# A change to a kernel

A Trainium2 kernel in raw Bass. Each change is traced through the code before it is run; then its result is given, and at the end why.

## The inputs

From the reference program:

~~~python
D_MODEL = 1024
BATCH = 1
SEQ = 256
DEPTH = 2
GRID_W = 64
N_BRANCH = 4
BRANCH_W = 256
HEAD_DIM = 64
ATT_HEADS = 4
ATT_KV_HEADS = 2
ATT_BLOCK = 128
ROPE_THETA = 10000.0
QK_EPS = 1e-6
RW_HEADS = 4
RW_DECAY_LORA = 64
RW_A_LORA = 64
RW_G_LORA = 128
RW_GN_EPS = 64e-5
RW_SIZES = (BRANCH_W, BRANCH_W, BRANCH_W, RW_DECAY_LORA, RW_DECAY_LORA, RW_A_LORA, RW_G_LORA)
RW_COLS = sum(RW_SIZES)
S5_GROUP = 16
S5_GROUPS = BRANCH_W // S5_GROUP
S5_STATE = 64
ML_HEADS = 4
ML_CHUNK = 64
ML_CONV_W = 5
IN_SIZES = (ATT_HEADS * HEAD_DIM, ATT_KV_HEADS * HEAD_DIM, ATT_KV_HEADS * HEAD_DIM, RW_COLS, BRANCH_W,
            2 * BRANCH_W, BRANCH_W, 2 * ML_HEADS, 2 * ML_HEADS, BRANCH_W)
IN_COLS = sum(IN_SIZES)
D_FF = 2816
N_EXPERTS = 8
TOP_K = 2
D_FF_EXPERT = 3584
N_DENSE = (DEPTH + 1) // 2
N_MOE = DEPTH // 2
ALPHA = (2 * DEPTH) ** 0.25
BETA = (8 * DEPTH) ** -0.25
LN_EPS = 1e-5
kernel_name = 'hybrid_gated_parallel_encoder'
~~~

The reference program's inputs, by name, type and shape:

~~~text
x: float32 [1, 256, 1024]
w_in: float32 [2, 1024, 2896]
b_in: float32 [2, 2896]
att_gq: float32 [2, 64]
att_gk: float32 [2, 64]
rw_mix: float32 [2, 2, 1088]
rw_w0: float32 [2, 2, 256]
rw_w2: float32 [2, 2, 64, 256]
rw_a0: float32 [2, 256]
rw_a2: float32 [2, 64, 256]
rw_g2: float32 [2, 128, 256]
rw_kk: float32 [2, 256]
rw_ka: float32 [2, 256]
rw_rk: float32 [2, 4, 64]
rw_ln_g: float32 [2, 256]
rw_ln_b: float32 [2, 256]
s5_lam_re: float32 [2, 2, 16, 64]
s5_lam_im: float32 [2, 2, 16, 64]
s5_log_dt: float32 [2, 2, 16]
s5_b_re: float32 [2, 16, 64, 16]
s5_b_im: float32 [2, 16, 64, 16]
s5_c_re: float32 [2, 2, 16, 16, 64]
s5_c_im: float32 [2, 2, 16, 16, 64]
s5_d: float32 [2, 256]
s5_glu_w: float32 [2, 256, 256]
s5_glu_b: float32 [2, 256]
ml_conv_w: float32 [2, 5, 512]
ml_conv_b: float32 [2, 512]
ml_ib: float32 [2, 2, 4]
ml_fb: float32 [2, 2, 4]
w_gate: float32 [2, 4, 1024, 1024]
b_gate: float32 [2, 4, 1024]
w_branch: float32 [2, 4, 256, 1024]
w_out: float32 [2, 1024, 1024]
ln1_g: float32 [2, 1024]
ln1_b: float32 [2, 1024]
ffn_w1: float32 [1, 1024, 2816]
ffn_w3: float32 [1, 1024, 2816]
ffn_w2: float32 [1, 2816, 1024]
moe_router: float32 [1, 1024, 8]
moe_w1: float32 [1, 8, 1024, 3584]
moe_w3: float32 [1, 8, 1024, 3584]
moe_w2: float32 [1, 8, 3584, 1024]
ln2_g: float32 [2, 1024]
ln2_b: float32 [2, 1024]
~~~

## The kernel

This version passes the check below. Parts that the changes do not touch are left out, as marked.

~~~python
from contextlib import ExitStack
import numpy as np
import concourse.bass as bass
from concourse import mybir
from concourse.alu_op_type import AluOpType as ALU
F32 = mybir.dt.float32
I32 = mybir.dt.int32
U32 = mybir.dt.uint32
ACT = mybir.ActivationFunctionType
AX = mybir.AxisListType.X
P = 128
T = 256
TT = T // P
D = 1024
KT = D // P
DEPTH = 2
# ... lines 17 to 25 left out
ALPHA = (2 * DEPTH) ** 0.25
# ... lines 27 to 31 left out
RING = 4
EX_RING = 7
UNIT = 3 * KT * P
PITCH = T + 4
NTILE = 23
(U0, Q0, K0, V0, R0, RK0, RV0, WD, GL, AIF, MQ0, MV0, MO0) = (0, 2, 4, 5, 6, 8, 10, 12, 13, 14, 15, 19, 21)
# ... lines 38 to 43 stand in the diff
BRANCHES = [br for br, k in MERGE_UNITS if k == 4]
EX_STEPS = DFE // P
STRIP = 64
# ... lines 47 to 49 left out
PV = {}
# ... lines 51 to 55 left out
PM = {}
for _name, _n in [("a2", W), ("g2", W), ("w2", W), ("bre", 2 * P), ("bim", 2 * P), ("cre", 512), ("cim", 512),
                  ("glu", 2 * W), ("router", KT * NE)]:
    PM[_name] = (sum(n for _, n in PM.values()), _n)
NPM = sum(n for _, n in PM.values())
CO = {}
# ... lines 62 to 68 stand in the diff
def constants():
    c = np.zeros((P, NCO), np.float32)
    def put(name, a):
        at, n = CO[name]
        c[:, at:at + n] = np.asarray(a, np.float32).reshape(P, n)
# ... lines 74 to 95 left out
    for d in range(2):
        for lev in range(6):
            s = 1 << lev
            pair = j // (2 * s) == i // (2 * s)
# ... lines 100 to 111 left out
    put("tie", np.broadcast_to([1e6] + [NE - 1 - e for e in range(1, NE)], (P, NE)))
    put("places", np.broadcast_to(np.concatenate([k * np.array(PLACES) for k in (1, 2, 3)]), (P, 3 * NE)))
    put("turn", np.broadcast_to(TURN, (P, NE)))
# ... lines 115 to 121 stand in the diff
    shape = list(a.shape)
    shape[axis] = n
    return a.to_broadcast(shape)
def encoder(nc, A):
    with ExitStack() as ctx:
# ... lines 127 to 130 left out
        banks = [ctx.enter_context(nc.psum_tensor(f"bank{i}", [P, 512], F32)) for i in range(8)]
        RB = 6
        ring = sb("ring", [P, RING, UNIT])
        x_tok = sb("x_tok", [P, TT, D])
        xT = sb("xT", [P, KT, T])
# ... lines 136 to 149 left out
        arena = sb("arena", [P, ARENA])
        def area(at, *shape):
            n = int(np.prod(shape))
            assert at + n <= ARENA, (at, shape)
            v = arena[:, at:at + n]
            if len(shape) == 1:
                return v
            names = "abcde"[:len(shape)]
            return v.rearrange(f"p ({' '.join(names)}) -> p {' '.join(names)}", **dict(zip(names, shape)))
        def C(name, k=0, n=None):
            at, m = CO[name]
            return cst[:, at + k:at + (m if n is None else k + n)]
        def V(name, k=0, n=1):
            at, _ = PV[name]
            return pv[:, at + k:at + k + n]
        def M(name, k=0, n=None):
            at, m = PM[name]
# ... lines 167 to 169 left out
        S = {n: sem(n) for n in (
# ... lines 171 to 174 left out
            "rw_sq", "rw_ss", "rw_bonus", "rw_V", "rw_cum", "rw_exp", "rw_feat", "rw_tok", "rw_M", "rw_CT", "rw_P",
            "rw_X", "rw_XT", "rw_Z", "rw_U", "rw_Y", "rw_S", "rw_yc", "rw_ysq", "rw_rs", "rw_done",
            "s5_par", "s5_mag", "s5_c", "s5_bu", "s5_rn", "s5_fr", "s5_cos", "s5_sin", "s5_prod", "s5_read", "s5_poly", "s5_th", "s5_g",
# ... lines 178 to 184 stand in the diff
            "ys_ready", "yT_turned", "ys_lo", "ys_hi",
            "z_filled", "z_init", "z_added", "selw_turned", "y_part", "xs_staged", "xg_gathered",
            "xg_moved", "part_filled")}
        slot_loaded = [sem(f"slot{i}_loaded") for i in range(RING)]
        extra_loaded = [sem(f"extra{i}_loaded") for i in range(EX_RING - RING)]
        issued = {}
        def inc(ins, name):
            issued[name] = issued.get(name, 0) + 1
            return ins.then_inc(S[name], 1)
        def stepper(eng, own):
            def step(ins, name=None, hold=True):
                name = name or own
                inc(ins, name)
                if hold:
                    eng.wait_ge(S[name], issued[name])
            return step
        units = {}
        stream = []
        def slot(u):
            return ring[:, u % RING, :]
        def add_unit(key, src, shape):
            u = len(stream)
            n = int(np.prod(shape))
            names = "abc"[:len(shape)]
            dst = slot(u)[:, 0:n].rearrange(f"p ({' '.join(names)}) -> p {' '.join(names)}",
                                            **dict(zip(names, shape)))
            units[key] = u
            stream.append((key, src, dst))
        first_ff = {}
        for L in range(DEPTH):
            for k, (j, n) in enumerate(IN_UNITS):
                add_unit(("in", L, k), A["w_in"][L, j:j + n].rearrange("n p c -> p n c"), (n, D))
            for br, k in MERGE_UNITS:
# ... lines 218 to 220 left out
                else:
                    add_unit(("branch", L, br), A["w_branch"][L, br], (2, D))
            for k in range(4):
                add_unit(("out", L, k), A["w_out"][L, k], (2, D))
# ... lines 225 to 231 stand in the diff
            u = units[key]
            pe.wait_ge(slot_loaded[u % RING], 16 * slot_uses(u))
            return stream[u][2]
        jobs, job_at = [], {}
        unfilled, filled_at = [], {}
        unit_end = {}
        used_before = {}
# ... lines 239 to 295 left out
        def sums_done(L, br, k):
            return 16 * L + 4 * BRANCHES.index(br) + k + 1
        extra = [area(UNIT * k, UNIT) for k in range(EX_RING - RING)]
# ... lines 299 to 304 stand in the diff
        sel, selw, selwT = area(15396, TT, CAP), area(18640, TT, P), area(15780, T)
        ro = area(16036, 40, 16)
        logitsT = area(16800, T)
        CAPP = 96
        yT = area(17100, 2, KT, CAPP)
# ... lines 310 to 317 stand in the diff
            elif kt % 2 == 0 and tt:
                name, value = ("xT_ready", 4 * (call - 1) + 3) if kt < 4 else ("xT_ready_dve", 2 * (call - 1) + 1)
                eng.wait_ge(S[name], value + kt % 4 // 2)
# ... lines 321 to 328 stand in the diff
        HIDDEN_BANK, HIDDEN_LAST = (0, 1, 0, 1, 0, 1, 4), (3, 3, 2, 2, 2, 2, 7)
        ACTIVE_H = ff_h.rearrange("p a b -> p (a b)")[:, 0:EX_RING * CAP].rearrange("p (a b) -> p a b", a=EX_RING)
# ... lines 331 to 340 left out
        def _(pe):
            releases = {}
            def open_bank(name, release, count=None, bank=None):
                n = len(jobs)
                releases[release] = count or releases.get(release, 0) + 1
                if bank is None:
                    if n >= RB:
                        pe.wait_ge(S[jobs[n - RB][0]], jobs[n - RB][1])
# ... lines 349 to 360 left out
            def unit_ends(key, name):
                unit_end[units[key]] = (name, issued[name])
# ... lines 363 to 378 left out
            def project_first(tt, kts):
                w = unit_wait(pe, ("in", 1, 0))
                if tt == 0 and kts[0] == 0:
                    open_bank(("in", 1, 0), "p_ready", bank=6)
                for kt in kts:
                    wait_xT(pe, 2, tt, kt)
                    for j in range(2):
                        last = mm(banks[6][:, j * T + tt * P:j * T + (tt + 1) * P], w[:, j, kt * P:(kt + 1) * P],
                                  xT[:, kt, tt * P:(tt + 1) * P], start=(tt == kt == j == 0), stop=(kt == KT - 1),
                                  skip_group_check=True)
# ... lines 389 to 391 left out
            def hidden_first(tt, kts):
                u0 = first_ff[0]
                for i in range(2):
                    if tt == 0 and kts[0] == 0:
                        pe.wait_ge(slot_loaded[i], 16 * slot_uses(u0 + i))
                    for g in range(2):
                        for kt in kts:
                            if i == g == 0:
                                wait_xT(pe, 1, tt, kt)
                            last = mm(banks[6 + i][:, g * T + tt * P:g * T + (tt + 1) * P],
                                      ring[:, i, (g * KT + kt) * P:(g * KT + kt + 1) * P],
# ... lines 403 to 409 stand in the diff
                for kt in kts:
                    wait_xT(pe, 3, tt, kt)
                    for c in range(0, P, STRIP):
                        o = tt * P + c
                        last = mm(banks[6][c:c + STRIP, tt * NE:(tt + 1) * NE], xT[:, kt, o:o + STRIP],
                                  M("router", kt * NE, NE), start=(tt == kt == 0), stop=(kt == KT - 1),
# ... lines 416 to 427 stand in the diff
                for k, (j0, n) in list(enumerate(IN_UNITS))[L:]:
                    if j:
                        w = unit_wait(pe, ("in", L, k))
# ... lines 431 to 433 left out
                    for i in range(n):
                        if j == 1:
                            unit_wait(pe, ("in", L, k))
# ... lines 437 to 667 left out
            def s5_read(L, n):
                d, half = n // 2, n % 2
# ... lines 670 to 672 left out
                for k in range(4):
                    for i in range(4):
                        col = (0, 1, 2, 2)[k]
                        last = mm(banks[6 + half][32 * i:32 * i + 32, 0:T],
                                  s5_cc[:, col, (d * S5T + half * 4 + i) * 32:(d * S5T + half * 4 + i + 1) * 32],
                                  s5_pr[k][:, i, :], start=(d == 0 and k == 0), stop=(d == 1 and k == 3),
                                  skip_group_check=True)
# ... lines 680 to 760 left out
            def branch(L, br, quarters, halves=(0, 1), bank=None):
                w = unit_wait(pe, ("branch", L, br))
# ... lines 763 to 780 left out
            def out_projection(L):
                b = [banks[job_at["out", L, k]] for k in range(4)]
                for u in range(4):
                    w = unit_wait(pe, ("out", L, u))
                    pe.wait_ge(S["mg_done"], 4 * L + u + 1)
# ... lines 786 to 788 left out
                    for c, k in order:
                        kt = 2 * u + c
                        last = mm(b[k][:, :], merged[:, kt, (k // 2) * P:(k // 2 + 1) * P],
                                  w[:, c, (k % 2) * 512:(k % 2 + 1) * 512], start=False, stop=(kt == KT - 1),
                                  skip_group_check=True)
                        if kt == KT - 1:
                            fill(last)
                    if u < 3:
                        inc(last, "unit_used")
                    unit_ends(("out", L, u), "unit_used" if u < 3 else "bank_filled")
# ... lines 799 to 838 stand in the diff
                z_start(range(0, 2))
                pe.wait_ge(S["ro_done"], 1)
                b = open_bank(("rank",), "dve_freed", bank=7)
# ... lines 842 to 847 left out
            def z_start(parts):
                for k in parts:
                    residual(banks[2 + k], k // 2, k % 2, False).then_inc(S["z_filled"], 1)
            def experts():
# ... lines 852 to 869 left out
                def block(it, at, n):
                    loads = pe.snap(at * 16)
                    steps = pe.snap(at * EX_RING)
                    def hidden(s):
                        sem_, before = ex_loaded[s]
                        pe.wait_ge(sem_, loads + 16 * (before + 1))
                        pe.wait_ge(S["h_ready"], steps + (h0 + s - HIDDEN_LAST[s] + 1))
                        strips(ex_slot[s], xg, banks[HIDDEN_BANK[s]], n)
                    def down(s):
                        pe.wait_ge(S["h_ready"], steps + (h0 + s + 1))
                        for dt in range(KT):
                            for c in range(0, P, STRIP):
                                o = 2 * D + dt * P + c
                                last = mm(banks[2 + dt // 4][c:c + STRIP, dt % 4 * CAP:dt % 4 * CAP + n],
                                          ex_slot[s][:, o:o + STRIP], ACTIVE_H[:, s, 0:n],
                                          start=(s == 0 and dt % 4 == 0), stop=(s == EX_RING - 1),
                                          skip_group_check=True)
                        last.then_inc(S["unit_used"], 1)
# ... lines 888 to 949 left out
            def strips(w, rhs, bank, n):
                for g in range(2):
                    for kt in range(KT):
                        for c in range(0, P, STRIP):
                            at = (g * KT + kt) * P + c
# ... lines 955 to 985 left out
        def flat(a):
            return a.rearrange("p a b -> p (a b)")
        @block.scalar
        def _(act):
# ... lines 990 to 1048 left out
            def s5_tables(L, part):
                q = lambda k: s5_q[:, k, :]
                if part == 0:
                    act.wait_ge(S["s5_par"], 3 * L + 1)
                    step(f(q(1), V("ldt", 0, 16), ACT.Exp), "s5_mag")
                if part == 1:
                    act.wait_ge(S["s5_par"], 3 * L + 2)
                    step(f(q(5), q(2), ACT.Exp), "s5_mag")
                    act.wait_ge(S["s5_par"], 3 * L + 3)
                    step(f(q(9), q(8), ACT.Sin, scale=3.14159250), "s5_mag")
                    step(f(q(11), q(8), ACT.Abs), None)
                    step(f(q(10), q(11), ACT.Sin, scale=-3.14159250, bias=HALFPI), "s5_mag")
# ... lines 1061 to 1206 left out
            def norm(k, scale):
                f(small[:, 60:61], C("ones", 0, 1), ACT.Sqrt)
                for tt in range(TT):
                    if tt and k < 3:
                        read_xT(k + 1, ((0, 0, (0, 1)),))
                    act.wait_ge(S["ln_sum"], TT * k + tt + 1)
# ... lines 1213 to 1216 left out
            def gate_hidden(s, i, n, bank, first=False, before=0):
                act.wait_ge(S["h_filled"], before + (s + 1))
                if not first:
# ... lines 1220 to 1234 stand in the diff
                for k, kt in enumerate(kts):
                    f(xg[:, kt, :], banks[bank][:, k * CAP:(k + 1) * CAP], ACT.Identity, scale=ln_cols[:, 2, 0, kt:kt + 1],
                      bias=ln_cols[:, 2, 1, kt:kt + 1]).then_inc(S["xg_ready"], 1)
# ... lines 1238 to 1244 left out
                with act.Fori(0, passes) as ps:
                    for e in range(NE):
                        it = act.snap(ps * NE + e)
                        steps = act.snap(it * EX_STEPS)
                        at = act.snap(it * BLOCKS)
                        for s in range(EX_STEPS):
                            b = s // EX_RING
                            if s % EX_RING == 0:
                                if b or e:
                                    act.wait_ge(S["xg_gathered"], at + b)
# ... lines 1255 to 1259 left out
                nc.scalar.copy(ys[0:CAP, 0:512], banks[0][0:CAP, :]).then_inc(S["ys_lo"], 1)
            act.dma_start(pv[:, :], A["pv"][0]).then_inc(S["pv_loaded"], 16)
            act.dma_start(cst[:, 0:EARLY], A["cst"][:, 0:EARLY]).then_inc(S["early_loaded"], 16)
            act.wait_ge(S["x_hi_loaded"], 16)
            act.dma_start(pm[:, :], A["pm"][0]).then_inc(S["pm_loaded"], 16)
# ... lines 1265 to 1286 left out
        def _(dve):
# ... lines 1288 to 1330 left out
            def s5_tables(L, part):
# ... lines 1332 to 1569 left out
            def s5(L):
                q = lambda k: s5_q[:, k, :]
                s5_fraction(L, 0)
                for n in range(4):
                    cos, sin = s5_cos[n % 2], s5_sin[n % 2]
                    d, half = n // 2, n % 2
# ... lines 1576 to 1621 left out
            def mlstm(L):
# ... lines 1623 to 1636 left out
                def weights(h):
                    dve.wait_ge(S["ml_E"], 4 * L + h + 1)
                    dve.wait_ge(S["ml_S"], 4 * L + h + 1)
                    pair = lambda a: a.rearrange("p a b c -> p a (b c)")
# ... lines 1641 to 1677 left out
            def products(L, br, quarters):
                for k in quarters:
                    b = bank_of(dve, ("br", L, br, k))
                    dve.wait_ge(S["mg_gate"], gates_done(L, br, k))
                    dst = flat(merged[:, 2 * k:2 * k + 2, :])
                    t = mg_t if br else mg_t0
                    step(stt(dst if br == 2 else t, gate_chunk(br, k), 1.0, b[:, :], ALU.add, ALU.mult), "mg_sum")
# ... lines 1685 to 1701 stand in the diff
                            o = slice(hf * 512, (hf + 1) * 512)
                            step(stt(x_tok[:, tt, o], sums(tt, hf), ln_mv[:, tt, 0:1], ln_gb[:, 0, o], ALU.subtract,
                                     ALU.mult), hold=hf == 1)
                    dve.wait_ge(S["ln_sd"], TT * k + tt + 1)
                    step(nc.vector.reciprocal(ln_rstd[:, tt:tt + 1], ln_rstd[:, tt:tt + 1]))
                    for hf in range(2):
                        o = slice(hf * 512, (hf + 1) * 512)
                        if k == 3:
                            step(stt(x_tok[:, tt, o], x_tok[:, tt, o], ln_rstd[:, tt:tt + 1], ln_gb[:, 1, o], ALU.mult,
                                     ALU.add), "ln_done", hold=False)
# ... lines 1712 to 1735 stand in the diff
                b = bank_of(dve, ("logits",))
                step(cp(R(1), b[:, 0:16]), "dve_freed")
                for tt in range(TT):
# ... lines 1739 to 1769 left out
            counts, key, place = ro[:, 11, 0:NE], ro[:, 28, 0:NE], ro[:, 28, NE:2 * NE]
# ... lines 1771 to 1804 left out
            def experts():
# ... lines 1806 to 1817 left out
                def expert(it, e):
                    steps = dve.snap(it * EX_STEPS)
                    at = dve.snap(it * BLOCKS)
                    y = yT[:, e % 2, :, :]
                    for s in range(EX_STEPS):
                        b, i = s // EX_RING, s % EX_RING
                        bank = banks[HIDDEN_BANK[i]]
# ... lines 1825 to 1867 left out
                for n, (bank, kts) in enumerate(FIRST_GATHERS[0:2]):
                    dve.wait_ge(S["xg_filled"], n + 1)
                    for k, kt in enumerate(kts):
                        normed(xg, kt, banks[bank][:, k * CAP:(k + 1) * CAP]).then_inc(S["xg_ready"], 1)
                dve.wait_ge(S["xg_ready"], KT)
# ... lines 1873 to 1879 left out
                with dve.Fori(0, passes) as ps:
                    for e in range(NE):
                        expert(dve.snap(ps * NE + e), e)
                    ts(rank9, rank9, PASS, None, ALU.subtract).then_inc(S["rank_moved"], 1)
# ... lines 1884 to 1887 left out
                cp(ys[0:CAP, 512:D], banks[1][0:CAP, :]).then_inc(S["ys_hi"], 1)
# ... lines 1889 to 1895 left out
            for L in range(DEPTH):
# ... lines 1897 to 1901 left out
                norm(2 * L, lambda tt, hf: bank_of(dve, ("out", L, 2 * tt + hf))[:, :], 0.5, "ln_z")
                if L == 0:
                    dve.wait_ge(S["ln_cols_loaded"], 16)
# ... lines 1905 to 1911 stand in the diff
                    router()
                    experts()
                    norm(3, final_sums, 1.0)
        @block.sync
        def _(sp):
            def load(u, end=None):
                _, src, dst = stream[u]
                if u >= RING:
                    name, value = unit_end[u - RING]
                    sp.wait_ge(S[name], value)
                sp.dma_start(dst, src).then_inc(slot_loaded[u % RING], 16)
            first = stream[0][2]
            sp.dma_start(xT[:, 0:4, :], A["xT"][:, 0:4, :]).then_inc(S["x_lo_loaded"], 16)
# ... lines 1925 to 1942 stand in the diff
                if s >= len(extra):
                    name, value = unit_end[first_ff[1] + s - len(extra) - RING]
                    sp.wait_ge(S[name], value)
                sp.dma_start(ex_slot[s], A["moe"][0, s]).then_inc(ex_loaded[s][0], 16)
            def expert_unit(steps, s, src):
                sp.wait_ge(S["unit_used"], steps + (used_before["experts"] + s - EX_RING + 1))
                sp.dma_start(ex_slot[s % EX_RING], src).then_inc(ex_loaded[s % EX_RING][0], 16)
            all_units = A["moe"].rearrange("e s p c -> (e s) p c")
            def one_pass(ps):
                for s in range(EX_RING, EX_STEPS):
                    expert_unit(ps * (NE * EX_STEPS), s, A["moe"][0, s])
                for e in range(1, NE):
                    unit = sp.value_load(ex_id[0:1, e:e + 1], min_val=0, max_val=NE - 1) * EX_STEPS
                    with sp.Fori(0, BLOCKS) as b:
                        steps = sp.snap((ps * NE + e) * EX_STEPS + b * EX_RING)
                        for i in range(EX_RING):
                            sp.wait_ge(S["unit_used"], steps + (used_before["experts"] + i - EX_RING + 1))
# ... lines 1960 to 1962 left out
            sp.wait_ge(S["passes_ready"], 1)
            sp.wait_ge(S["ids_ready"], 1)
# ... lines 1965 to 1971 left out
            for n in range(2 * TT):
                tt, o = n // 2, slice((n % 2) * 512, (n % 2 + 1) * 512)
                sp.wait_ge(S["ln_done"], n + 1)
                sp.dma_start(A["out"][tt * P:(tt + 1) * P, o], x_tok[:, tt, o]).then_inc(S["stored"], 16)
            sp.wait_ge(S["stored"], 16 * 2 * TT)
        @block.gpsimd
        def _(pool):
            nc.gpsimd.memset(proj[:, :, 0:2], 0.0)
            nc.gpsimd.memset(proj[:, :, 2 + T:PITCH], 0.0).then_inc(S["pads_zeroed"], 1)
            pool.dma_start(ln_cols[:, :, :, :], A["ln_cols"]).then_inc(S["ln_cols_loaded"], 16)
            pool.wait_ge(S["ml_done"], 1)
            pool.dma_start(pv[:, :], A["pv"][1]).then_inc(S["pv2_loaded"], 16)
            pool.dma_start(pm[:, :], A["pm"][1]).then_inc(S["pm2_loaded"], 16)
            pool.wait_ge(S["mg_done"], 4)
# ... lines 1986 to 1988 left out
            pool.dma_start(ln_gb[:, :, :], A["ln"].partition_broadcast(P)).then_inc(S["lnp_loaded"], 16)
# ... lines 1990 to 2008 left out
def tables(a):
    f = np.float32
    cols = in_columns()
    flat = cols.reshape(-1)
# ... lines 2013 to 2025 left out
    out["w_out"] = a["w_out"].reshape(DEPTH, 4, 2, P, D).transpose(0, 1, 3, 2, 4)
    def mlp(w1, w3, w2):
# ... lines 2028 to 2034 stand in the diff
                               for n in ("ln1", "ln2")]).transpose(3, 0, 1, 2)
    out["xT"] = a["x"][0].T.reshape(KT, P, T).transpose(1, 0, 2)
# ... lines 2037 to 2039 left out
    for L in range(DEPTH):
        def put(name, x, table=pv, at=PV):
            o, n = at[name]
            table[L, :, o:o + n] = x
# ... lines 2044 to 2056 left out
        for name, key in (("a0", "rw_a0"), ("kk", "rw_kk"), ("ka", "rw_ka"), ("rk", "rw_rk"), ("lng", "rw_ln_g"),
                          ("lnb", "rw_ln_b"), ("s5d", "s5_d"), ("glub", "s5_glu_b"), ("lre", "s5_lam_re"),
                          ("lim", "s5_lam_im"), ("convb", "ml_conv_b"), ("bgate", "b_gate")):
# ... lines 2060 to 2073 left out
        for name, key in (("bre", "s5_b_re"), ("bim", "s5_b_im")):
# ... lines 2075 to 2080 left out
        for name, key in (("cre", "s5_c_re"), ("cim", "s5_c_im")):
# ... lines 2082 to 2092 left out
def kernel(**inputs):
# ... lines 2094 to 2097 left out
    A, arrays = {}, {}
    for name, a in data.items():
        arrays[f"in_{name}"] = a
        A[name] = nc.dram_tensor(f"in_{name}", a.shape, mybir.dt.from_np(a.dtype), kind="ExternalInput").ap()
    A["out"] = nc.dram_tensor("out_x", (T, D), F32, kind="ExternalOutput").ap()
# ... lines 2103 to 2105 left out
~~~

## The check

Each version is built for the chip and then run in the instruction-level simulator with its race detector on. The run must end, and the outputs must be finite and agree with the reference within bounds. A version can fail by a data race, a semaphore race, a deadlock, NaN or inf, wrong values, a read of memory that it has not written, or a refusal by the build. The simulator fills memory that was never written with NaN and refuses most reads of bytes that still belong to an earlier tile. The race detector takes semaphore waits and drains, with what follows from them, as order. Queue order serves between TensorE's matmuls and transposes, except in the row-tile case below; on another engine it does not order a compute instruction's write after an earlier compute instruction's read, whatever the distance. It also counts as data races, when nothing orders them, two engines on one PSUM bank and 32-partition quadrant, reads included; two matmuls from different row tiles of one tiling mode into one bank and quadrant; and two Pool instructions in which different Q7 cores both read or both write the same 16 partitions, the cores being counted from each operand's start partition. A wait on an engine's compute instruction covers its earlier compute instructions. Most reads of SBUF or PSUM bytes last written under another tensor's name are refused, padding included.

## Change 1, to the kernel above

~~~diff
--- before.py
+++ after.py
@@ -38,6 +38,7 @@
 ROW_I, ROW_F = 64, 96
 IN_UNITS = [(0, 2)] + [(j, 3) for j in range(2, NTILE, 3)]
 FF_STEPS = DFF // P
+FF_PAIRS = FF_STEPS // 2
 MERGE_UNITS = [(2, 0), (2, 1), (2, 2), (2, 3), (2, 4), (0, 0), (0, 1), (0, 2), (0, 3), (1, 0), (1, 1), (1, 2), (1, 3),
                (0, 4), (3, 0), (1, 4), (3, 1), (3, 2), (3, 3), (3, 4)]
 GATES = [u for u in MERGE_UNITS if u[1] < 4]
@@ -62,7 +63,7 @@
 for _name, _n in [("trow", T), ("eps", 8), ("ones", P), ("ident", P), ("mean64", P), ("sum64", P), ("rot", P), ("cos", T), ("sin", T), ("cmask", 4 * CH),
                   ("lmask", 12 * CH), ("reset", T), ("win", 2 * 3 * P), ("before", P),
                   ("cap", CAP), ("eye64", CH), ("e8", NE), ("tie", NE), ("places", 3 * NE), ("skip", NE), ("turn", NE),
-                  ("resid", 2 * P)]:
+                  ("resid", 3 * P)]:
     CO[_name] = (sum(n for _, n in CO.values()), _n)
 NCO = sum(n for _, n in CO.values())
 EARLY = CO["ident"][0]
@@ -115,7 +116,7 @@
     put("skip", np.broadcast_to(PASS - np.array(PLACES), (P, NE)))
     put("e8", np.broadcast_to(np.arange(NE), (P, NE)))
     put("eps", np.broadcast_to([1e-6, 64e-5, 1e-5, np.pi / 2, 1.0, 4e-5, MAGIC, -MAGIC], (P, 8)))
-    put("resid", np.concatenate([ALPHA * np.eye(P), 2 * ALPHA * np.eye(P)], 1))
+    put("resid", np.concatenate([ALPHA * np.eye(P), 2 * ALPHA * np.eye(P), -ALPHA * np.eye(P)], 1))
     return c
 def bc(ap, axis, n):
     a = ap.unsqueeze(axis)
@@ -178,7 +179,8 @@
             "s5_glu", "s5_done",
             "ml_conv", "ml_tanh", "ml_qk", "ml_f", "ml_ln", "ml_rows", "ml_col", "ml_v", "ml_S", "ml_D", "ml_E",
             "ml_W", "ml_em", "ml_h", "ml_done", "ml_o", "ml_stored", "ml_G",
-            "mg_gate", "mg_sum", "mg_done", "ln_sum", "ln_sd", "ln_z", "ln_z2", "ln_done", "dn_half", "h_filled", "h_silu",
+            "x_sums", "up_first", "up_copied", "dn_copied", "up_sums", "up_freed", "gate_summed", "dn_sums", "dn_part",
+            "mg_gate", "mg_sum", "mg_done", "ln_sum", "ln_sd", "ln_z", "ln_z2", "ln_done", "h_filled", "h_silu",
             "h_ready", "y_lo", "y_hi",
             "ro_done", "ro_diff", "ro_exp", "sel_ready", "xg_filled", "xg_ready", "sc_filled",
             "wT_ready", "passes_ready", "ids_ready", "rank_moved",
@@ -225,7 +227,9 @@
             first_ff[L] = len(stream)
             if L == 0:
                 for s in range(FF_STEPS):
-                    add_unit(("ff", s), A["ffn"][s].unsqueeze(1), (1, UNIT))
+                    add_unit(("ff", s), A["ffn_up"][s].unsqueeze(1), (1, 2 * D))
+                for p in range(FF_PAIRS):
+                    add_unit(("down", p), A["ffn_down"][p], (2, D))
         def slot_uses(u):
             return u // RING + 1
         def unit_wait(pe, key):
@@ -299,6 +303,12 @@
         ln_gb = area(9216, 2, D)
         ln_bs, ln_mv, ln_rstd = area(11264, TT, 2, 6), area(11288, TT, 2), area(11292, TT)
         ff_sl, ff_h = area(11300, 2, T), area(11812, 4, T)
+        up_sum = [area(9216, 4, 512), area(12836, 4, 512)]
+        x_sum, h_all = area(7168, 4, 4, P), area(1536, FF_STEPS, T)
+        h_sum = area(0, 2, 4, P)
+        up_mix = area(14884, 8, P)
+        dn_sum = area(7168, 4, 512)
+        dn_mix = [area(9216 + 512 * k, 512) for k in range(4)]
         xg, xg_next = area(12836, KT, CAP), area(13604, KT, CAP)
         ys_part, x_cols = area(14372, 2 * P), area(14628, TT, 2 * P)
         ys = area(12836, D)
@@ -310,8 +320,8 @@
         z_sum = xT.rearrange("p k t -> p (k t)").rearrange("p (a d) -> p a d", a=TT)
         nine = [area(16676 + 20 * k, TT, NE + 2) for k in range(3)]
         rank9, choice9, weight9 = (a[:, :, 0:NE + 1] for a in nine)
-        def resid(doubled):
-            return C("resid", P * doubled, P)
+        def resid(kind):
+            return C("resid", P * kind, P)
         def wait_xT(eng, call, tt, kt):
             if kt % 4 == 0 and not tt:
                 eng.wait_ge(S["xT_ready"], 4 * (call - 1) + kt // 4 + 1)
@@ -321,8 +331,12 @@
         FILL_GATES = {0: (0, 3), 1: (1, 0), 2: (1, 1), 3: (1, 2), 4: (1, 3)}
         ROWS_LEVEL, TOKENS_LEVEL = 3, (1, 2)
         S5_BU_AT, S5_READ_AT, S5_ANGLE_AT = 1, {6: 0, 8: 1, 10: 2}, {1: 0, 3: 1, 5: 2, 7: 3}
-        S5_TABLES_AT, S5_WEIGHTS_AT = (4, 7, 12), 16
+        S5_TABLES_AT, S5_WEIGHTS_AT = (0, 2, 4), 6
         BRANCH_DONE = [("at_done", 4), ("rw_done", 1), ("s5_done", 1), ("ml_done", 1)]
+        UP_BANKS = ((0, 1, 4), (2, 3, 5))
+        DOWN_BANK = {"P1": 0, "P2": 4, "P3": 6, "P4": 5, "P5": 7, "P6": 1, "P7": 2}
+        DOWN_FIRST = ("P1", "P2", "P4", "P5", "P6", "P3", "P7")
+        DOWN_LAST = ("P1", "P2", "P6", "P5", "P3", "P7", "P4")
         FINAL_BANK = (4, 5, 7, 3)
         FIRST_GATHERS = ((0, (0, 1, 2, 3)), (1, (4, 5)), (7, (6, 7)))
         BLOCKS = EX_STEPS // EX_RING
@@ -403,7 +417,8 @@
                                       xT[:, kt, tt * P:(tt + 1) * P], start=(tt == kt == g == 0), stop=(kt == KT - 1),
                                       skip_group_check=True)
                     if tt:
-                        last.then_inc(S["h_filled"], 1)
+                        inc(last, "h_filled")
+                        unit_ends(("ff", i), "h_filled")
             def route_first(tt, kts):
                 if tt == 0 and kts[0] == 0:
                     open_bank(("logits",), "dve_freed", bank=6)
@@ -416,12 +431,12 @@
                                   skip_group_check=True)
                 if tt:
                     fill(last, ("logits",))
-            def residual(bank, tt, hf, doubled):
+            def residual(bank, tt, hf, kind, first=True):
                 for q in range(4):
                     for c in range(0, P, STRIP):
                         o = tt * P + c
-                        last = mm(bank[c:c + STRIP, q * P:(q + 1) * P], xT[:, 4 * hf + q, o:o + STRIP], resid(doubled),
-                                  start=(q == 0), stop=False, skip_group_check=True)
+                        last = mm(bank[c:c + STRIP, q * P:(q + 1) * P], xT[:, 4 * hf + q, o:o + STRIP], resid(kind),
+                                  start=(first and q == 0), stop=False, skip_group_check=True)
                 return last
             def project(L):
                 j = 2 * L
@@ -799,40 +814,68 @@
             def all_banks_free():
                 for n in range(max(0, len(jobs) - RB), len(jobs)):
                     pe.wait_ge(S[jobs[n][0]], jobs[n][1])
-            def h_products(w, bank):
-                for g in range(2):
-                    for kt in range(KT):
-                        last = mm(bank[:, g * T:(g + 1) * T], w[:, (g * KT + kt) * P:(g * KT + kt + 1) * P],
-                                  xT[:, kt, :], start=(kt == 0), stop=(kt == KT - 1))
-                last.then_inc(S["h_filled"], 1)
+            def hidden(n):
+                w = unit_wait(pe, ("ff", n))[:, 0, :]
+                a, b, first = (banks[k] for k in UP_BANKS[n % 2])
+                if n >= 4:
+                    pe.wait_ge(S["up_freed"], n - 3)
+                def product(out, left, right):
+                    for k in range(4):
+                        last = mm(out, left[:, k * P:(k + 1) * P], right[:, k, :], start=(k == 0), stop=(k == 3))
+                    return last
+                quarter = lambda g, half: w[:, (2 * g + half) * 512:(2 * g + half + 1) * 512]
+                x = lambda half, tt: xT[:, 4 * half:4 * half + 4, tt * P:(tt + 1) * P]
+                at = lambda bank, k: bank[:, k * P:(k + 1) * P]
+                sums = up_sum[n % 2]
+                inc(product(at(first, 0), quarter(0, 0), x(0, 0)), "up_first")
+                product(at(a, 0), quarter(0, 1), x(1, 0))
+                pe.wait_ge(S["x_sums"], 1)
+                product(at(b, 0), quarter(1, 1), x_sum[:, 3])
+                pe.wait_ge(S["up_sums"], n - 1)
+                product(at(b, 1), sums[:, 0], x_sum[:, 0])
+                product(at(a, 1), sums[:, 1], x_sum[:, 1])
+                product(at(b, 2), sums[:, 2], x_sum[:, 2])
+                inc(product(at(a, 2), sums[:, 3], x(1, 1)), "h_filled")
+                unit_ends(("ff", n), "h_filled")
+            def down(p):
+                w = unit_wait(pe, ("down", p))
+                h = lambda odd, tt: h_all[:, 2 * p + odd, tt * P:(tt + 1) * P]
+                half = lambda odd, hf: w[:, odd, hf * 512:(hf + 1) * 512]
+                sums, w_sums = h_sum[:, p % 2], up_sum[p % 2]
+                sides = {"P1": (h(0, 0), half(0, 0)), "P2": (h(1, 0), half(1, 0)), "P3": (sums[:, 3], half(1, 1)),
+                         "P4": (h(1, 1), w_sums[:, 3]), "P5": (sums[:, 0], w_sums[:, 0]),
+                         "P6": (sums[:, 1], w_sums[:, 1]), "P7": (sums[:, 2], w_sums[:, 2])}
+                end = p == FF_PAIRS - 1
+                if p == 0:
+                    pe.wait_ge(S["up_freed"], FF_STEPS - 3)
+                for k, name in enumerate(DOWN_LAST if end else DOWN_FIRST):
+                    if k == 2:
+                        pe.wait_ge(S["dn_sums"], p + 1)
+                    if p == 0 and name == "P7":
+                        pe.wait_ge(S["up_freed"], FF_STEPS - 2)
+                    left, right = sides[name]
+                    last = mm(banks[DOWN_BANK[name]][:, :], left, right,
+                              start=(p == 0 and name in ("P1", "P6", "P7")), stop=end, skip_group_check=True)
+                    if end:
+                        inc(last, "dn_part")
+                if not end:
+                    inc(last, "unit_used")
+                unit_ends(("down", p), "dn_part" if end else "unit_used")
             def dense():
-                assert (FF_STEPS - 2) % 4 == 0 and len(jobs) % RB == 0
-                u0 = first_ff[0]
-                assert u0 % RING == 0 and FF_STEPS % 4 == 2
-                used_before["dense"] = issued["unit_used"]
-                def hidden(s, i):
-                    pe.wait_ge(slot_loaded[i], 16 * (u0 // RING + 1) + (s - i) * 4)
-                    pe.wait_ge(S["h_ready"], s - 1)
-                    h_products(ring[:, i, :], banks[6 + i % 2])
-                def down(s, i, last_step=False):
-                    pe.wait_ge(S["h_ready"], s + 1)
-                    for k in range(4):
-                        last = mm(banks[2 + k][:, :], ff_h[:, i, (k // 2) * P:(k // 2 + 1) * P],
-                                  ring[:, i, 2 * D + (k % 2) * 512:2 * D + (k % 2 + 1) * 512],
-                                  start=False, stop=last_step, skip_group_check=True)
-                        if last_step and k == 1:
-                            last.then_inc(S["dn_half"], 1)
-                    last.then_inc(S["unit_used"], 1)
+                assert len(jobs) % RB == 0 and first_ff[0] % RING == 0
                 all_banks_free()
-                for k in range(4):
-                    residual(banks[2 + k], k // 2, k % 2, False)
-                down(0, 0)
-                with pe.Fori(0, FF_STEPS - 2, 4) as s:
-                    for i in range(4):
-                        hidden(s + i + 2, (i + 2) % 4)
-                        down(s + i + 1, (i + 1) % 4)
-                down(FF_STEPS - 1, (FF_STEPS - 1) % 4, True)
-                issued["unit_used"] += FF_STEPS
+                for n in range(2, FF_STEPS):
+                    hidden(n)
+                    if n == 3:
+                        pe.wait_ge(S["h_ready"], 2)
+                        residual(banks[DOWN_BANK["P3"]], 0, 1, 0)
+                        residual(banks[DOWN_BANK["P3"]], 1, 1, 2, first=False)
+                        residual(banks[DOWN_BANK["P5"]], 1, 1, 0)
+                pe.wait_ge(S["up_copied"], FF_STEPS - 2)
+                residual(banks[DOWN_BANK["P2"]], 0, 0, 0)
+                residual(banks[DOWN_BANK["P4"]], 1, 0, 0)
+                for p in range(FF_PAIRS):
+                    down(p)
             def router():
                 assert len(jobs) % RB == 0
                 all_banks_free()
@@ -1220,15 +1263,20 @@
                     act.wait_ge(S["h_ready"], before + (s - 1))
                 f(ff_sl[:, i % 2, 0:n], bank[:, 0:n], ACT.Silu).then_inc(S["h_silu"], 1)
             def dense():
-                for s in range(2):
-                    gate_hidden(s, s, T, banks[6 + s], first=True)
-                for s in range(2, FF_STEPS):
-                    gate_hidden(s, s, T, banks[6 + s % 2])
-                    if s == S5_TABLES_AT[0]:
-                        act.wait_ge(S["pv2_loaded"], 16)
-                        s5_tables(1, 0)
-                    if s == S5_TABLES_AT[1]:
-                        s5_tables(1, 1)
+                for n in range(2):
+                    gate_hidden(n, n, T, banks[6 + n], first=True)
+                for n in range(2, FF_STEPS):
+                    act.wait_ge(S["up_first"], n - 1)
+                    act.wait_ge(S["up_freed"], n - 2)
+                    step(nc.scalar.copy(up_mix[:, 7, :], banks[UP_BANKS[n % 2][2]][:, 0:P]), "up_copied", hold=False)
+                    act.wait_ge(S["gate_summed"], n - 1)
+                    act.wait_ge(S["h_ready"], n - 1)
+                    f(ff_sl[:, n % 2, :], flat(up_mix[:, 0:2, :]), ACT.Silu).then_inc(S["h_silu"], 1)
+                act.wait_ge(S["pv2_loaded"], 16)
+                s5_tables(1, 0)
+                s5_tables(1, 1)
+                act.wait_ge(S["dn_part"], 1)
+                step(nc.scalar.copy(dn_mix[3], banks[DOWN_BANK["P1"]][:, :]), "dn_copied", hold=False)
             def experts():
                 act.wait_ge(S["xg_filled"], 3)
                 bank, kts = FIRST_GATHERS[2]
@@ -1685,17 +1733,40 @@
                     if br != 2:
                         step(tt_(dst, dst, t, ALU.add), "mg_done" if br == NBR - 1 else None)
             def dense_sums(tt, hf):
-                if tt:
-                    dve.wait_ge(S["unit_used"], used_before["dense"] + FF_STEPS)
-                return banks[2 + 2 * tt + hf][:, :]
+                return dn_sum[:, 2 * tt + hf, :]
+            def down_mix(k):
+                P_ = lambda name: banks[DOWN_BANK[name]][:, :]
+                u2, u3, u4, p1 = dn_mix
+                c = lambda n: dn_sum[:, n, :]
+                if k == 0:
+                    dve.wait_ge(S["dn_copied"], 1)
+                    dve.wait_ge(S["dn_part"], 2)
+                    step(tt_(c(0), p1, P_("P2"), ALU.add), hold=False)
+                    dve.wait_ge(S["dn_part"], 3)
+                    step(tt_(u2, p1, P_("P6"), ALU.add))
+                if k == 1:
+                    dve.wait_ge(S["dn_part"], 4)
+                    step(tt_(u4, u2, P_("P5"), ALU.add))
+                    dve.wait_ge(S["dn_part"], 5)
+                    step(tt_(c(1), u4, P_("P3"), ALU.add))
+                if k == 2:
+                    dve.wait_ge(S["dn_part"], 6)
+                    step(tt_(u3, u2, P_("P7"), ALU.add))
+                    dve.wait_ge(S["dn_part"], 7)
+                    step(tt_(c(2), u3, P_("P4"), ALU.add), hold=False)
+                    step(tt_(c(3), u3, P_("P5"), ALU.add))
             def final_sums(tt, hf):
                 dve.wait_ge(S["sc_filled"], tt + 1)
                 return banks[FINAL_BANK[2 * tt + hf]][:, :]
             def norm(k, sums, scale, name=None):
                 for tt in range(TT):
                     for hf in range(2):
+                        if k == 1 and tt == 0:
+                            down_mix(hf)
                         step(nc.vector.bn_stats(ln_bs[:, tt, hf, :], sums(tt, hf)), hold=hf == 1)
                     step(nc.vector.bn_aggr(ln_mv[:, tt, :], flat(ln_bs[:, tt, :, :])), "ln_sum")
+                    if k == 1 and tt == 0:
+                        down_mix(2)
                     if k == 3:
                         dve.wait_ge(S["lnp_loaded"], 16)
                         for hf in range(2):
@@ -1712,24 +1783,85 @@
                         else:
                             step(ts(x_tok[:, tt, o], sums(tt, hf), ln_mv[:, tt, 0:1], ln_rstd[:, tt:tt + 1], ALU.subtract,
                                     ALU.mult), name, hold=False)
-            def gate_hidden(s, i, n, bank, before=None):
-                dve.wait_ge(S["h_silu"], s + 1)
-                if before is not None:
-                    dve.wait_ge(S["unit_used"], s - 3 + before)
-                tt_(ff_h[:, i, 0:n], ff_sl[:, i % 2, 0:n], bank[:, n:2 * n], ALU.mult).then_inc(S["h_ready"], 1)
+            def x_sums():
+                b11, b12, b21, b22 = (xT[:, 4 * half:4 * half + 4, tt * P:(tt + 1) * P] for half in range(2)
+                                      for tt in range(2))
+                t = lambda k: x_sum[:, k]
+                dve.wait_ge(S["xT_ready"], 4)
+                dve.wait_ge(S["xT_ready_dve"], 2)
+                step(tt_(t(2), b22, b12, ALU.subtract), hold=False)
+                step(tt_(t(0), b12, b11, ALU.subtract))
+                step(tt_(t(1), b22, t(0), ALU.subtract))
+                step(tt_(t(3), b21, t(1), ALU.subtract), "x_sums", hold=False)
+            def loaded(key):
+                u = units[key]
+                dve.wait_ge(slot_loaded[u % RING], 16 * slot_uses(u))
+                return stream[u][2]
+            def up_sums(n):
+                w = loaded(("ff", n))[:, 0, :]
+                a11, a12, a21, a22 = (w[:, 512 * k:512 * (k + 1)] for k in range(4))
+                s_ = lambda k: up_sum[n % 2][:, k]
+                step(tt_(s_(2), a11, a21, ALU.subtract), hold=False)
+                step(tt_(s_(0), a21, a22, ALU.add))
+                step(tt_(s_(1), s_(0), a11, ALU.subtract))
+                step(tt_(s_(3), a12, s_(1), ALU.subtract), "up_sums", hold=False)
+            def down_sums(p):
+                w = loaded(("down", p))
+                b11, b12, b21, b22 = (w[:, odd, hf * 512:(hf + 1) * 512] for odd in range(2) for hf in range(2))
+                t = lambda k: up_sum[p % 2][:, k]
+                a11, a21, a12, a22 = (h_all[:, 2 * p + odd, tt * P:(tt + 1) * P] for odd in range(2) for tt in range(2))
+                s_ = lambda k: h_sum[:, p % 2, k]
+                step(tt_(t(2), b22, b12, ALU.subtract), hold=False)
+                step(tt_(s_(2), a11, a21, ALU.subtract), hold=False)
+                step(tt_(s_(0), a21, a22, ALU.add), hold=False)
+                step(tt_(t(0), b12, b11, ALU.subtract))
+                step(tt_(s_(1), s_(0), a11, ALU.subtract), hold=False)
+                step(tt_(t(1), b22, t(0), ALU.subtract))
+                step(tt_(s_(3), a12, s_(1), ALU.subtract), hold=False)
+                step(tt_(t(3), b21, t(1), ALU.subtract), "dn_sums", hold=False)
+            def up_mixed(n):
+                dve.wait_ge(S["h_filled"], n + 1)
+                a, b, _ = (banks[k] for k in UP_BANKS[n % 2])
+                part = lambda bank, k, m=1: bank[:, k * P:(k + m) * P]
+                pair = lambda bank, k: part(bank, k, 2).rearrange("p (a t) -> p a t", a=2)
+                dve.wait_ge(S["up_copied"], n - 1)
+                step(tt_(up_mix[:, 0:3:2, :], bc(up_mix[:, 7, :], 1, 2), pair(a, 0), ALU.add))
+                step(tt_(up_mix[:, 3:5, :], bc(up_mix[:, 2, :], 1, 2), pair(b, 1), ALU.add))
+                step(tt_(up_mix[:, 1, :], up_mix[:, 3, :], part(a, 2), ALU.add), "gate_summed", hold=False)
+                step(tt_(up_mix[:, 5:7, :], bc(up_mix[:, 4, :], 1, 2), pair(b, 0), ALU.add), "up_freed", hold=False)
             def dense():
-                for s in range(4):
-                    gate_hidden(s, s, T, banks[6 + s % 2])
-                for s in range(4, FF_STEPS):
-                    gate_hidden(s, s % 4, T, banks[6 + s % 2], used_before["dense"])
-                    if s == S5_TABLES_AT[0]:
+                x_sums()
+                for n in range(2, 4):
+                    up_sums(n)
+                for n in range(2):
+                    dve.wait_ge(S["h_silu"], n + 1)
+                    tt_(h_all[:, n, :], ff_sl[:, n % 2, :], banks[6 + n][:, T:2 * T], ALU.mult).then_inc(S["h_ready"], 1)
+                for n in range(2, FF_STEPS):
+                    up_mixed(n)
+                    if n + 2 < FF_STEPS:
+                        up_sums(n + 2)
+                    else:
+                        dve.wait_ge(S["h_ready"], 2 * (n + 3 - FF_STEPS))
+                        down_sums(n + 2 - FF_STEPS)
+                    dve.wait_ge(S["up_freed"], n - 1)
+                    dve.wait_ge(S["h_silu"], n + 1)
+                    tt_(h_all[:, n, :], ff_sl[:, n % 2, :], flat(up_mix[:, 5:7, :]), ALU.mult).then_inc(S["h_ready"], 1)
+                dve.wait_ge(S["h_ready"], FF_STEPS)
+                for p in range(FF_PAIRS):
+                    if p + 2 < FF_PAIRS:
+                        dve.wait_ge(*down_done(p))
+                        down_sums(p + 2)
+                    if p == S5_TABLES_AT[0]:
                         dve.wait_ge(S["pv2_loaded"], 16)
                         params(1)
-                    if s in S5_TABLES_AT:
-                        s5_tables(1, S5_TABLES_AT.index(s))
-                    if s == S5_WEIGHTS_AT:
+                    if p in S5_TABLES_AT:
+                        s5_tables(1, S5_TABLES_AT.index(p))
+                    if p == S5_WEIGHTS_AT:
                         dve.wait_ge(S["pm2_loaded"], 16)
                         output_weights(1)
+            def down_done(p):
+                name, value = unit_end[units["down", p]]
+                return S[name], value
             def router():
                 R = lambda k: ro[:, k, :]
                 w2_ = lambda a: a.rearrange("p (t e) -> p t e", t=2)
@@ -1905,7 +2037,6 @@
                 read_xT(2 * L + 1)
                 if L == 0:
                     dense()
-                    dve.wait_ge(S["dn_half"], 1)
                     norm(1, dense_sums, 1.0, "ln_z2")
                     read_xT(2)
                 else:
@@ -1925,18 +2056,7 @@
             sp.dma_start(first[:, 0, :], A["w_in"][0, 0]).then_inc(S["w0_loaded"], 16)
             sp.dma_start(xT[:, 4:KT, :], A["xT"][:, 4:KT, :]).then_inc(S["x_hi_loaded"], 16)
             sp.dma_start(first[:, 1, :], A["w_in"][0, 1]).then_inc(slot_loaded[0], 16)
-            u0, u1 = first_ff[0], first_ff[0] + FF_STEPS
-            for s in range(FF_STEPS):
-                unit_end[u0 + s] = ("unit_used", used_before["dense"] + s + 1)
-            for u in range(1, u0 + 4):
-                load(u)
-            fours = A["ffn"][4:4 * (FF_STEPS // 4)].rearrange("(q i) p c -> q i p c", i=4)
-            with sp.Fori(0, FF_STEPS // 4 - 1) as q:
-                for i in range(4):
-                    sp.wait_ge(S["unit_used"], used_before["dense"] + 4 * q + i + 1)
-                    sp.dma_start(ring[:, i, :], fours[bass.ds(q, 1), i].rearrange("o p c -> p (o c)"))\
-                        .then_inc(slot_loaded[i], 16)
-            for u in range(u0 + 4 * (FF_STEPS // 4), first_ff[1]):
+            for u in range(1, first_ff[1]):
                 load(u)
             sp.wait_ge(S["ml_done"], DEPTH)
             for s in range(EX_RING):
@@ -2028,7 +2148,9 @@
         n = w1.shape[-1] // P
         up = [w.reshape(KT, P, n, P).transpose(2, 1, 0, 3).reshape(n, P, D) for w in (w1, w3)]
         return np.concatenate(up + [w2.reshape(n, P, D)], 2)
-    out["ffn"] = mlp(a["ffn_w1"][0], a["ffn_w3"][0], a["ffn_w2"][0])
+    ffn = mlp(a["ffn_w1"][0], a["ffn_w3"][0], a["ffn_w2"][0])
+    out["ffn_up"] = ffn[:, :, 0:2 * D]
+    out["ffn_down"] = ffn[:, :, 2 * D:].reshape(FF_PAIRS, 2, P, D).transpose(0, 2, 1, 3)
     out["moe"] = np.stack([mlp(a["moe_w1"][0, e], a["moe_w3"][0, e], a["moe_w2"][0, e]) for e in range(NE)])
     out["ln"] = np.stack([a["ln2_g"][-1], a["ln2_b"][-1]])
     out["ln_cols"] = np.stack([np.stack([a[n + x][L].reshape(KT, P) for x in ("_g", "_b")]) for L in range(DEPTH)
~~~

### Trace

1. Hunks in order.
- `FF_PAIRS = FF_STEPS // 2`: 22 // 2 = 11.
- `resid` gains a third P-wide block, -ALPHA·I.
- Semaphores `x_sums` to `dn_part` are added and `dn_half` is dropped.
- Stream: 22 `("ff", s)` units of 2·D, then 11 `("down", p)` units.
- Arena views: `up_sum`, `x_sum`, `h_all`, `h_sum`, `up_mix`, `dn_sum`, `dn_mix`.
- `resid(kind)`, new S5 positions, `UP_BANKS`, `DOWN_BANK`, `DOWN_FIRST`, `DOWN_LAST`.
- PE: `hidden_first` counts, `residual(..., first)`, `hidden`, `down`, `dense`.
- ACT: `dense`. DVE: `down_mix`, `norm`, the sums, `up_mixed`, `dense`.
- SP: one loop of `load`. Host: `ffn_up`, `ffn_down`.

2. Is the up algebra right? The left blocks are a11, a12 (gate halves) and a21, a22 (up halves), with S1 = a21+a22, S2 = S1-a11, S3 = a11-a21, S4 = a12-S2. `x_sums` gives T1, T2, T3 and b21-T2, so P4 carries a flipped sign and is added. `up_mix[0]` = P1+P2, `[2]` = P1+P6, `[3]` = U2+P5, `[4]` = U2+P7, `[1]` = U4+P3, `[5]` = U3+P4, `[6]` = U3+P5. These are the four blocks of Winograd's scheme, so the values are correct.

3. Up banks. hidden(2) uses 0, 1, 4; hidden(3) uses 2, 3, 5; hidden(4) waits `up_freed` 1, which is up_mixed(2). That DVE work waited for `up_copied` 1, so ACT's read of bank 4 is covered as well. At n = 21 the wait is 18, meaning up_mixed(19). Each `tt_` has one PSUM input, which the Trainium skill allows for VectorE. Several finished products share a bank; each `start=True` clears written bits and not data, as the Trainium skill's PSUM page states, so finished blocks survive.

4. Does `up_mix` get overwritten early? ACT's copy n waits `up_freed` n-2, after up_mixed(n-1) read row 7. Rows 0 and 1 are read by the Silu, and DVE waits `h_silu` n+1 before the next round. Rows 5 and 6 are read by the h_all(n) multiply; the next round's first held step covers that read before rows 5 and 6 are written. `ff_sl` slot n%2 is guarded by `h_ready` n-1. No race here.

5. Up sums and ring. up_sums(n+2) overwrites `up_sum[n % 2]` after up_mixed(n) waited `h_filled` n+1, so hidden(n) has finished. PE waits `up_sums` n-1 before `h_filled`, and SP reloads on `h_filled`, so DVE's ring reads precede the reload. The same chain holds for down units through `dn_sums` and `unit_used`, or `dn_part` for the last one.

6. Residual and down banks. P3 (bank 6) and P5 (bank 7) are seeded after `h_ready` 2, when the first gates have left those banks. P2 (4) and P4 (5) follow `up_copied` 20. P1 (0) and P6 (1) follow `up_freed` 19, which is up_mixed(20); P7 (2) follows 20. P3 holds α(x01-x11) and P5 holds αx11, so C12 gets αx01 and C22 gets αx11. `first=False` adds where the bits were set. Correct.

7. Reads of `h_all` by down(p) before its own `dn_sums` wait: p = 0 reads tiles 0 and 1, covered by `h_ready` 2; p = 1 is covered by the earlier `dn_sums` 1 wait, issued after DVE's h_all(19); p = 10 reads 20 and 21, covered by `dn_sums` 10, after DVE waited `h_ready` 22. Closed.

8. Waits for progress. At p, DVE waits `down_done(p)` and makes sums p+2; PE at p+1 needs sums p+2 as a count, already made during the previous DVE trip or the up loop. The first trip has sums 1 and 2 made at n = 20 and 21. ACT's S5 work comes after all its Silus and waits only on DVE. No cycle appears in the printed lines; the S5 bodies are left out.

9. The final down trip. p = 10, so `w_sums = up_sum[p % 2]` is `up_sum[0] = area(9216, 4, 512)`. Its chunks start at 9216, 9728, 10240, 10752. The new scratch is `dn_mix = [area(9216 + 512 * k, 512) for k in range(4)]`: the same four chunks. `u2, u3, u4, p1 = dn_mix` puts u2 on chunk 0, u3 on 1, u4 on 2, p1 on 3. Does the order `DOWN_LAST = ("P1", "P2", "P6", "P5", "P3", "P7", "P4")` retire each chunk first?

10. ACT runs `act.wait_ge(S["dn_part"], 1)` and then copies P1 into `dn_mix[3]`, words 10752 to 11263. `dn_part` 1 means only P1 is finished. P4 reads `w_sums[:, 3]`, those same bytes, and is the seventh product, with its increment at `dn_part` 7. PE has no wait on `dn_copied`, and ACT has none on `dn_part` 7. Nothing orders this write against P4's read. The `dn_sums` 11 wait on PE orders only DVE's writing of the chunk before the read.

11. Could parity save it? DFF = 2816, FF_STEPS = 22, FF_PAIRS = 11, last p = 10, even; `down_sums(10)` writes `up_sum[0]`. It does not. Two more overlaps of the same kind follow: u2 goes to chunk 0 after `dn_part` 3, while P5 (fourth) reads `w_sums[:, 0]`; u4 goes to chunk 2 after `dn_part` 4, while P7 (sixth) reads `w_sums[:, 2]`. Only u3 (chunk 1, after `dn_part` 6, P6 being third) is safe.

12. Remaining places. `dn_sum` lies over `x_sum`, long finished with. `h_filled`, `h_silu` and `h_ready` still total 22 before the experts. Where `ln_gb` is loaded, where the S5 tables lie, and how `ex_slot` follows the shifted stream rest on left-out lines and decide nothing here.

13. The algebra, banks and ring hold. The fault is the scratch `dn_mix` placed over the even `up_sum`, which the last pair still feeds to PE. ACT's write to chunk 3 against P4's read is unordered on every schedule, and the detector reports it as soon as the pair executes; wrong numbers would be the later symptom. A data race is forecast.

Verdict before the run: it fails with a data race (chance of passing: 4 in 100).

### Result

The version failed with a data race.

~~~text
RaceCondition: Single-core race (core 0)
WRITE(arena) without proper synchronization with prior op READ(arena) which is PE instruction #2187, but this WRITE is only synchronized with PE instructions through #2181.
Prior Instruction I-2655 :  PE Matmult out=[dt.float32@bank5_set:[[512, 128], [1, 512]]] in=[dt.float32@arena_set+10752:[[19328, 128], [1, 512]], dt.float32@arena_set+7040:[[19328, 128], [1, 128]]] start_tensor_calc=False stop_tensor_calc=True tile_size=(128, 128) tile_position=(0, 0)  update:S[dn_part]++1
Current Instruction I-6550 : ACT TensorCopy wait:S[dn_part]>=1 out=[dt.float32@arena_set+10752:[[19328, 128], [1, 512]]] in=[dt.float32@bank0_set:[[512, 128], [1, 512]]]  update:S[dn_copied]++1
~~~

## Trying a fix

Steps 9 to 11 found it: I-6550 is ACT's write of `dn_mix[3]` at 10752, I-2655 the P4 matmul into bank 5. The other buffer, `up_sum[1]`, has its last reader in `down(9)`, before `dn_part` 1. Moving `dn_mix` there cures u2 and u4 too.

~~~diff
--- before.py
+++ after.py
@@ -309,5 +309,5 @@
         up_mix = area(14884, 8, P)
         dn_sum = area(7168, 4, 512)
-        dn_mix = [area(9216 + 512 * k, 512) for k in range(4)]
+        dn_mix = [area(12836 + 512 * k, 512) for k in range(4)]
         xg, xg_next = area(12836, KT, CAP), area(13604, KT, CAP)
         ys_part, x_cols = area(14372, 2 * P), area(14628, TT, 2 * P)
~~~

The four chunks fill 12836 to 14883, exactly `up_sum[1]`. Products of `down(9)` precede `dn_part` 1, and its `dn_sums` 10 wait orders DVE's older writes. `up_mix` starts at 14884, so nothing spills. The space total is unchanged. `xg`, `ys_part` and `x_cols` use these bytes only later, likely ordered behind the norm. The remaining risk lies in left-out layer 1 lines and in a later fault this race hid. Chance of passing: 88 in 100.

The patched version passed the check.

The run confirms that the race is gone and that the check finds no further fault; the patched version was not run on a chip. The patch cures the fault and adds no wait. It gives up no overlap or part of the change. ACT could instead wait for `dn_part` 7 before its copy, but then the DVE combining would wait for the last product. The forecast's later users of these bytes were partly guessed from left-out lines.

## Why change 1 failed

The deciding rule comes from the message: a wait on `dn_part` orders a write only after PE work up to the instruction that raised the count, not after products issued later.

Before the change these lines had no such scratch. DVE's norm read the sums straight from banks 2 to 5, and `down` took its operands from the ring and `ff_h`, which nothing overwrote for combining.

A chip could be harmed too (not run): the Trainium skill's architecture page says engines run in parallel and unsynchronized access to the same memory is a real hazard. P4 could multiply by copied P1 values.

The trace in hindsight. The forecast before the first run was right, by the right cause; steps 9 and 10 decided it.

Step 8 is false where it says ACT's S5 work "waits only on DVE": `act.wait_ge(S["pv2_loaded"], 16)` stands before it, and that count comes from a Pool DMA.

Step 11's two further overlaps, u2 with P5 and u4 with P7, recount correctly; no message reached them, and the patched version has neither, as `dn_mix` moved. Its pass settles for the simulator the doubts on deadlock, banks and values. Steps 8 and 12 rested partly on left-out lines: DVE's S5 bodies, where the S5 tables lie, the three lines just before `ln_gb`'s load, and `ex_slot`. Both steps overstate this: ACT's `s5_tables`, with its `s5_par` waits, is printed, and so are `ln_gb`'s area and the Pool DMA that loads it.

To carry over. When scratch for combining results is laid over a double-buffered operand, find by parity which buffer the last trip still reads, and compare each scratch write's wait count with the position of the last product that reads those words.
